# A change to a kernel

A Trainium2 kernel in Tile. Each change is traced through the code before it is run; then its result is given, and at the end why.

## The inputs

From the reference program:

~~~python
D_MODEL = 2048
BATCH = 1
SEQ = 512
DEPTH = 1
GRID_W = 64
CTX_LEN = 256
HEAD_DIM = 128
GDN_HEADS = 8
ATTN_HEADS = 8
KV_HEADS = 2
GQA_GROUP = ATTN_HEADS // KV_HEADS
GDN_WIDTH = GDN_HEADS * HEAD_DIM
ATTN_WIDTH = ATTN_HEADS * HEAD_DIM
KV_WIDTH = KV_HEADS * HEAD_DIM
MIX_WIDTH = GDN_WIDTH + ATTN_WIDTH
IN_COLS = 3 * GDN_WIDTH + GDN_WIDTH + 4 * GDN_HEADS + ATTN_WIDTH + 2 * KV_WIDTH + ATTN_WIDTH
CONV_K = 5
CHUNK = 64
Q_BLOCK = 128
ROPE_THETA = 10000.0
ROPE_HALF = HEAD_DIM // 4
EPS = 1e-6
kernel_name = 'hymba_style_gdn_gqa_diffusion_block'
_drawn_inputs = setup_inputs
def setup_inputs(seed: int = 0) -> dict:
    key = jax.random.key(seed)
    ks = jax.random.split(key, 16)
    nrm = jax.random.normal
    dt = jnp.exp(jax.random.uniform(ks[10], (DEPTH, 2, GDN_HEADS), minval=np.log(1e-3), maxval=np.log(1e-1)))
    return {
        'x': nrm(ks[0], (BATCH, SEQ, D_MODEL), jnp.float32),
        'c': nrm(ks[1], (BATCH, D_MODEL), jnp.float32),
        'ctx': nrm(ks[2], (BATCH, CTX_LEN, D_MODEL), jnp.float32),
        'c_ctx': nrm(ks[3], (D_MODEL,), jnp.float32),
        'w_ada': nrm(ks[4], (DEPTH, D_MODEL, 3 * D_MODEL), jnp.float32) * D_MODEL ** -0.5,
        'b_ada': nrm(ks[5], (DEPTH, 3 * D_MODEL), jnp.float32) * 0.02,
        'norm_w': 1.0 + 0.02 * nrm(ks[6], (DEPTH, D_MODEL), jnp.float32),
        'w_in': nrm(ks[7], (DEPTH, D_MODEL, IN_COLS), jnp.float32) * D_MODEL ** -0.5,
        'conv_w': nrm(ks[8], (DEPTH, CONV_K, 3 * GDN_WIDTH), jnp.float32) * CONV_K ** -0.5,
        'a_log': jnp.log(jax.random.uniform(ks[9], (DEPTH, 2, GDN_HEADS), minval=1.0, maxval=16.0)),
        'dt_bias': dt + jnp.log(-jnp.expm1(-dt)),
        'gdn_norm_w': 1.0 + 0.02 * nrm(ks[11], (DEPTH, HEAD_DIM), jnp.float32),
        'q_norm_w': 1.0 + 0.02 * nrm(ks[12], (DEPTH, HEAD_DIM), jnp.float32),
        'k_norm_w': 1.0 + 0.02 * nrm(ks[13], (DEPTH, HEAD_DIM), jnp.float32),
        'w_out': nrm(ks[14], (DEPTH, MIX_WIDTH, D_MODEL), jnp.float32) * MIX_WIDTH ** -0.5,
        'final_norm_w': 1.0 + 0.02 * nrm(ks[15], (D_MODEL,), jnp.float32),
    }
def setup_inputs(seed=0):
    import zlib
    import numpy as np
    out = dict(_drawn_inputs(seed))
    spreads = {}
    factors = {'b_ada': 3.036,
     'norm_w': 6.168,
     'gdn_norm_w': 8.0,
     'q_norm_w': 8.0,
     'k_norm_w': 8.0,
     'final_norm_w': 2.754}
    for name, (base, spread) in spreads.items():
        noise = np.random.default_rng([zlib.crc32(name.encode()), seed]).standard_normal(out[name].shape)
        drawn = base * np.exp(spread * noise) if base else spread * noise
        out[name] = __import__('jax').numpy.asarray(drawn.astype(out[name].dtype))
    for name, factor in factors.items():
        out[name] = (out[name] * factor).astype(out[name].dtype)
    return out
~~~

## The kernel

This version passes the check below. Parts that the changes do not touch are left out, as marked.

~~~python
from contextlib import ExitStack
import numpy as np
import concourse.bass as bass
import concourse.tile as tile
from concourse import mybir
F32 = mybir.dt.float32
F32R = mybir.dt.float32r
AF = mybir.ActivationFunctionType
ALU = mybir.AluOpType
AX = mybir.AxisListType
PS = bass.MemoryType.PSUM
DR = bass.MemoryType.DRAM
D = 2048
KT = D // 128
G_BUFS, C_BUFS, CA_BUFS = 1, 2, 1
QSPILL = 3
FK, FP, FS, FE, FV, FQ, FR = 6, 2, 10, 4, 4, 3, 3
GB, PB_, PR_ = 2, 3, 3
SEQ = 512
CTX = 256
NTOK = SEQ + CTX
NH = 8
EPS = 1e-6
NEG = -30000.0
COL_Q, COL_K, COL_V, COL_ZG = 0, 1024, 2048, 3072
COL_G, COL_QA, COL_KA, COL_VA, COL_ZA = 4096, 4128, 5152, 5408, 5664
def shape_constants():
# ... lines 28 to 46 left out
    half = 32
    inv = (np.float32(10000.0) ** (-np.arange(half, dtype=np.float32) / np.float32(half))).astype(np.float32)
    row = (pos // 64).astype(np.float32)
# ... lines 50 to 52 left out
    cc = np.stack([cos, cos], 2).reshape(SEQ, 128)
# ... lines 54 to 57 left out
def build(tc, a):
    nc = tc.nc
    V, S, G, T, SY = nc.vector, nc.scalar, nc.gpsimd, nc.tensor, nc.sync
# ... lines 61 to 63 left out
    def pool(name, bufs=1, **kw):
        return es.enter_context(tc.tile_pool(name=name, bufs=bufs, **kw))
    dram = pool("dram", 1, space=DR)
    cst = pool("cst", 1)
    wp = pool("wp", 1)
    PP = pool("psl", 2, space=PS)
# ... lines 70 to 80 left out
    ident, ones = cmain[:, 0:128], cmain[:, 128:256]
# ... lines 82 to 89 left out
    gsc = {}
    for nm in ("beta", "gcum", "negeg", "esuf"):
        gsc[nm] = cst.tile([128, 96], F32, name=nm)
    egl = cst.tile([128, 2, 96], F32, name="egl")
    scol = cst.tile([128, KT], F32, name="scol")
    cnt = [0]
    def split(raw, nm, lo_eng=None):
# ... lines 97 to 102 left out
        (lo_eng or G).tensor_tensor(out=lo, in0=raw, in1=hi, op=ALU.subtract)
        return hi, lo
    def wpiece(src, nm, shape, lo_eng=None):
        raw = wp.tile([128, 512], F32, tag="wraw", bufs=3, name=f"wraw_{nm}")
        v = raw
        if shape is not None:
            v = raw.rearrange("p (a b) -> p a b", b=shape)
        SY.dma_start(v, src)
        hi, lo = split(raw, nm, lo_eng)
        if shape is not None:
            hi = hi.rearrange("p (a b) -> p a b", b=shape)
            lo = lo.rearrange("p (a b) -> p a b", b=shape)
        return hi, lo
    def mm3(out, lh, ll, rh, rl, start, stop):
        T.matmul(out, lhsT=lh, rhs=rh, start=start, stop=False, skip_group_check=True)
        T.matmul(out, lhsT=lh, rhs=rl, start=False, stop=False, skip_group_check=True)
        T.matmul(out, lhsT=ll, rhs=rh, start=False, stop=stop, skip_group_check=True)
    def proj_tile(col, nm, pl, pc=None):
        for _ in proj_steps(col, nm, pl, pc):
            pass
    def proj_steps(col, nm, pl, pc=None):
        for kq in range(4):
            src = w_in[kq * 512:(kq + 1) * 512, col:col + 128].rearrange("(k p) c -> p k c", p=128)
            hi, lo = wpiece(src, f"{nm}_{kq}", 128)
            for k4 in range(4):
                k = kq * 4 + k4
                for lw, first, last in ((hi[:, k4], True, False), (lo[:, k4], False, True)):
                    for rt in ((hh, hl) if first else (hh,)):
                        st = k == 0 and first and rt is hh
                        sp = k == KT - 1 and last
# ... lines 133 to 139 stand in the diff
    PB = es_g.enter_context(tc.tile_pool(name="psb", bufs=1, space=PS))
    PQ = es_g.enter_context(tc.tile_pool(name="psq", bufs=1, space=PS))
    def gtile(shape, nm):
        return PG.tile(shape, F32, tag="g", name=nm)
    def stile(shape, nm, tag):
        return PQ.tile(shape, F32, tag=tag, name=nm)
    def conv(t, nm, pl, pc):
        n = SEQ + (CTX + 2 if pc is not None else 0)
        off = n - SEQ
        raw = next_craw()
        if pc is not None:
            S.copy(raw[:, 2:2 + CTX], pc)
        else:
            raw = raw[:, CTX + 2:]
        S.copy(raw[:, off + 2:off + 2 + SEQ], pl)
        acc = cvp.tile([128, 770], F32, tag="cacc", bufs=CA_BUFS, name=f"cacc_{nm}")
        acc = acc[:, :n]
        def w(j):
            return cvT[:, j * 24 + t:j * 24 + t + 1]
        S.activation(acc, raw[:, 0:n], AF.Copy, scale=w(0))
        for j in range(1, 5):
            V.scalar_tensor_tensor(out=acc, in0=raw[:, j:j + n], scalar=w(j), in1=acc,
                                   op0=ALU.mult, op1=ALU.add)
        e = raw[:, 2:]
        if pc is not None:
            S.activation(e[:, :CTX], acc[:, :CTX], AF.Tanh)
# ... lines 166 to 169 left out
        G.tensor_tensor(out=x, in0=x, in1=expo[p][:, :n], op=ALU.pow)
# ... lines 171 to 185 left out
    T.transpose(out=pv[:, 0:97], in_=vrow, identity=ident[:97, :97])
    T.transpose(out=pv[:, 128:248], in_=crow, identity=ident[:120, :120])
    V.tensor_copy(vT, pv[:, 0:97])
    V.tensor_scalar(out=cvT, in0=pv[:, 128:248], scalar1=0.5, scalar2=None, op0=ALU.mult)
# ... lines 190 to 193 left out
    V.tensor_scalar(out=sg, in0=sg, scalar1=0.5, scalar2=0.5, op0=ALU.mult, op1=ALU.add)
# ... lines 195 to 198 left out
    V.tensor_scalar(out=b1, in0=vT[:, 16:32], scalar1=1.0, scalar2=None, op0=ALU.add)
    def ada(k):
        ada_ps = gtile([128, 256], f"ada{k}")
        wt = None
        for kk in range(KT):
            if kk % 4 == 0:
                wt = p0.tile([128, 4, 2, 128], F32, tag="wada", bufs=4, name=f"wada{k}_{kk}")
                for s in range(2):
                    src = w_ada[kk * 128:(kk + 4) * 128, s * D + k * 128:s * D + (k + 1) * 128]
# ... lines 208 to 217 left out
        V.tensor_reduce(out=md, in_=tp.rearrange("p s (g m) -> p s m g", g=4)[:, :, 0:2], axis=AX.X, op=ALU.add)
        V.tensor_scalar(out=md[:, 0], in0=md[:, 0], scalar1=vT[:, k:k + 1], scalar2=None, op0=ALU.add)
        V.tensor_scalar(out=md[:, 1], in0=md[:, 1], scalar1=b1[:, k:k + 1], scalar2=vT[:, 48 + k:49 + k],
                        op0=ALU.add, op1=ALU.mult)
# ... lines 222 to 225 left out
    for t in range(6):
        src = a["ctx"][0, t * 128:(t + 1) * 128] if t < 2 else a["x"][0, (t - 2) * 128:(t - 1) * 128]
# ... lines 228 to 235 left out
        V.tensor_tensor(out=ssx[:, t:t + 1], in0=ssh[:, t, 0:1], in1=ssh[:, t, 1:2], op=ALU.add)
        V.tensor_scalar(out=ssx[:, t:t + 1], in0=ssx[:, t:t + 1], scalar1=1.0 / D, scalar2=EPS,
                        op0=ALU.mult, op1=ALU.add)
        power(ssx[:, t:t + 1], -0.5)
        V.tensor_scalar(out=xs[:, t], in0=xs[:, t], scalar1=ssx[:, t:t + 1], scalar2=None, op0=ALU.mult)
    wg = p0.tile([128, KT, 32], F32, name="wg")
    SY.dma_start(wg, w_in[:, COL_G:COL_G + 32].rearrange("(k p) c -> p k c", p=128))
    klat = PP.tile([128, SEQ], F32, tag="pl", name="klat0")
    qlat = stile([128, SEQ], "qlat0", "o")
    vlat = PP.tile([128, SEQ], F32, tag="pl", name="vlat0")
    cctx = PC.tile([128, 2, CTX], F32, tag="pc", name="cctx0")
    gps = PB.tile([128, 256], F32, tag="b", name="gps")
    for k in range(KT):
# ... lines 249 to 253 left out
            xt = stile([128, (t1 - t0) * 128], f"xt{k}_{m}", "ks"[m])
# ... lines 255 to 259 left out
        for m_, tsl in ((0, slice(CTX, NTOK)), (1, slice(0, CTX))):
            S.copy(hh[m_][:, k], hf[:, tsl])
            V.tensor_tensor(out=hl[m_][:, k], in0=hf[:, tsl], in1=hh[m_][:, k], op=ALU.subtract)
        for j in range(3):
            T.matmul(gps[32 * j:32 * j + 32], lhsT=wg[:, k], rhs=hf[:, 256 * j:256 * j + 256],
                     start=k == 0, stop=k == KT - 1, skip_group_check=True)
        src = w_in[k * 128:(k + 1) * 128, 0:3072].rearrange("p (s c) -> p s c", s=3)[:, :, 0:128]
        raw = wp.tile([128, 512], F32, tag="wraw", bufs=3, name=f"wraw0_{k}")
        hi = wp.tile([128, 512], F32R, tag="whi", bufs=3, name=f"whi0_{k}")
        lo = wp.tile([128, 512], F32R, tag="wlo", bufs=3, name=f"wlo0_{k}")
        SY.dma_start(raw[:, 0:384].rearrange("p (s c) -> p s c", s=3), src)
        S.copy(hi[:, :384], raw[:, :384])
        G.tensor_tensor(out=lo[:, :384], in0=raw[:, :384], in1=hi[:, :384], op=ALU.subtract)
        for s, pl, pcx in ((1, klat, 0), (2, vlat, 1), (0, qlat, None)):
            for lw, rt, fi, la in ((hi, hh, True, False), (hi, hl, False, False), (lo, hh, False, True)):
                lw = lw[:, s * 128:(s + 1) * 128]
                T.matmul(pl, lhsT=lw, rhs=rt[0][:, k], start=k == 0 and fi, stop=k == KT - 1 and la,
                         skip_group_check=True)
                if pcx is not None:
                    T.matmul(cctx[:, pcx], lhsT=lw, rhs=rt[1][:, k], start=k == 0 and fi and pcx == 0,
                             stop=k == KT - 1 and la, skip_group_check=True)
    es0.close()
    es1 = ExitStack()
    p1 = es1.enter_context(tc.tile_pool(name="p1", bufs=1, side="right", reuse_waits="tile"))
    ctri = p1.tile([128, 512], F32, name="ctri")
    tri = [ctri[:, i * 128:(i + 1) * 128] for i in range(4)]
    SY.dma_start(ctri, a["ctri"])
# ... lines 287 to 303 stand in the diff
    SY.dma_start(adt[:, 1], a["dt_bias"].rearrange("b d h -> b (d h)").to_broadcast([128, 16]))
    ep = p1.tile([128, 96], F32, name="ep")
# ... lines 306 to 335 stand in the diff
        cols = slice(h0 * 12, h1 * 12)
        z, u, s_, w_ = [t[:, cols] for t in (zg, ug, s_g, w_g)]
        gg = gg_[:, h0:h1]
        V.tensor_scalar(out=s_, in0=u, scalar1=2.0, scalar2=None, op0=ALU.add)
        V.reciprocal(s_, s_)
        mul(V, s_, s_, u)
        mul(V, w_, s_, s_)
        V.tensor_scalar(out=u, in0=w_, scalar1=1.0 / 17.0, scalar2=None, op0=ALU.mult)
        for d in (15, 13, 11, 9, 7, 5, 3):
            V.scalar_tensor_tensor(out=u, in0=u, scalar=1.0 / d, in1=w_, op0=ALU.add, op1=ALU.mult)
        V.scalar_tensor_tensor(out=u, in0=u, scalar=1.0, in1=s_, op0=ALU.add, op1=ALU.mult)
# ... lines 347 to 355 stand in the diff
                         skip_group_check=True)
        for hf_ in range(2):
            pr = slice(64 * hf_, 64 * hf_ + 64)
            T.matmul(gtot[hf_], lhsT=ones[pr], rhs=flat(gg)[pr], start=True, stop=True, skip_group_check=True)
        V.tensor_copy(gsc["gcum"][:, cols], gcp[:, 0])
        S.activation(gsc["negeg"][:, cols], gcp[:, 0], AF.Exp)
        S.activation(gsc["esuf"][:, cols], gcp[:, 1], AF.Exp)
# ... lines 363 to 368 stand in the diff
        egts = egts_[0:n]
        V.tensor_copy(gts, gtr)
# ... lines 371 to 377 stand in the diff
    for t in craw:
        for i in (0, CTX + 2, NTOK + 4):
            G.memset(t[:, i:i + 2], 0.0)
    ncraw = [0]
    def next_craw():
        ncraw[0] += 1
        return craw[ncraw[0] % 2]
# ... lines 385 to 393 stand in the diff
        silu(V, kq[:, 4:8, 64:128], x[:, 4:8], y[:, 4:8])
# ... lines 395 to 417 stand in the diff
        ss = gp.tile([128, 10], F32, tag="ss", bufs=2, name=f"ss{nm}")
        NT = gp.tile([128, 6, 64], F32, tag="NT", bufs=1, name=f"NT{nm}")
        jk = NT[:, 0:2].rearrange("p a b -> p (a b)")
        t1 = gtile([128, 4, 128], f"t1{nm}")
        t2 = gtile([128, 4, 128], f"t2{nm}")
        for p in range(4):
            T.transpose(out=t1[:, p], in_=kq[:, p], identity=ident)
# ... lines 425 to 435 stand in the diff
        S.copy(ktok[:, 0:2], t3)
        for p in range(2):
            S.activation(jk, t3[:, p], AF.Square, accum_out=ss[:, 8 + p:9 + p])
        sk = gp.tile([128, 6], F32, tag="sk", bufs=2, name=f"sk{nm}")
        sq = gp.tile([128, 4], F32, tag="sq", bufs=2, name=f"sq{nm}")
        V.tensor_scalar(out=sk[0:64, 2:6], in0=ss[0:64, 0:4], scalar1=EPS, scalar2=None, op0=ALU.add)
        V.tensor_scalar(out=sk[64:128, 2:6], in0=ss[64:128, 4:8], scalar1=EPS, scalar2=None, op0=ALU.add)
        V.tensor_scalar(out=sk[:, 0:2], in0=ss[:, 8:10], scalar1=EPS, scalar2=None, op0=ALU.add)
        V.tensor_scalar(out=sq[64:128], in0=ss[64:128, 0:4], scalar1=EPS, scalar2=EPS * 128.0,
                        op0=ALU.add, op1=ALU.mult)
        V.tensor_scalar(out=sq[0:64], in0=ss[0:64, 4:8], scalar1=EPS, scalar2=EPS * 128.0,
                        op0=ALU.add, op1=ALU.mult)
        rk2 = gp.tile([128, 6], F32, tag="rk2", bufs=2, name=f"rk2{nm}")
        vin = gp.tile([128, 6], F32, tag="vin", bufs=2, name=f"vin{nm}")
        V.reciprocal(rk2, sk)
        G.tensor_tensor(out=vin, in0=sk, in1=expo[0.5][:, :6], op=ALU.pow)
        cc = gp.tile([128, 2, 12], F32, tag="cc", bufs=2, name=f"cc{nm}")
        V.tensor_tensor(out=cc[:, 0].rearrange("p (v q) -> p v q", v=2),
                        in0=gsc["beta"][:, col].rearrange("p (v q) -> p v q", v=2),
                        in1=rk2.unsqueeze(1).to_broadcast([128, 2, 6]), op=ALU.mult)
        V.tensor_scalar(out=cc[:, 1], in0=cc[:, 0], scalar1=-1.0, scalar2=None, op0=ALU.mult)
        gr = gp.tile([128, 12, 64], F32, tag="gr", bufs=2, name=f"gr{nm}")
        for s in range(2):
            src = growd[s:s + 1, col].rearrange("s r t -> s (r t)").to_broadcast([64, 768])
            SY.dma_start(gr[64 * s:64 * s + 64].rearrange("p r t -> p (r t)"), src)
        V.tensor_tensor(out=gr, in0=gr, in1=gsc["gcum"][:, col].unsqueeze(2).to_broadcast([128, 12, 64]),
                        op=ALU.subtract)
        for v in range(2):
            V.tensor_tensor(out=gr[:, v * 6:v * 6 + 6], in0=gr[:, v * 6:v * 6 + 6],
                            in1=masks[v].unsqueeze(1).to_broadcast([128, 6, 64]), op=ALU.min)
        S.activation(gr, gr, AF.Exp)
        qe = gp.tile([128, 2, 4, 128], F32, tag="qe", bufs=2, name=f"qe{nm}")
        for s in range(2):
            src = egrowd[s:s + 1, col].rearrange("s (v q) t -> s v q t", v=2)
            for v in range(2):
                SY.dma_start(qe[:, v, :, 64 - 64 * s:128 - 64 * s], src[:, v, 2:6].to_broadcast([128, 4, 64]))
# ... lines 472 to 487 stand in the diff
        for s in range(2):
            pr = slice(64 * s, 64 * s + 64)
            for v in range(2):
                mul(V, IBv[pr, v, :, 64 - 64 * s:128 - 64 * s], gq[pr, :, 1], grv[pr, v, 2:6])
        AT = gr
# ... lines 493 to 498 stand in the diff
            for blk in range(2):
# ... lines 500 to 512 stand in the diff
            for blk in range(2):
                b, bi = half * 64 + blk * 32, half * 2 + blk
                cb = slice(blk * 32, blk * 32 + 32)
                for v in range(2):
                    src = AT[b:b + 32, v * 6:v * 6 + 6, cb] if v == half else NT[b:b + 32, :, cb]
                    SY.dma_start(nd[bi * 12 + v * 6:bi * 12 + v * 6 + 6].rearrange("w j i -> j w i"), src)
# ... lines 519 to 525 stand in the diff
                n = 15 - m
                tv = tm[:, :m * n].rearrange("w (j i) -> w j i", i=n)
                V.tensor_tensor(out=tv, in0=NE[:, 0:m, m:m + 1].to_broadcast([96, m, n]),
                                in1=NE[:, m:m + 1, m + 1:].to_broadcast([96, m, n]), op=ALU.mult)
                V.tensor_tensor(out=NE[:, 0:m, m + 1:], in0=NE[:, 0:m, m + 1:], in1=tv, op=ALU.add)
        nd2 = nd2s[h % 2]
# ... lines 532 to 537 stand in the diff
            SY.dma_start(DD[bi * 32:bi * 32 + 32], nd2[bi * 12:bi * 12 + 12].rearrange("w j i -> j w i"))
# ... lines 539 to 544 stand in the diff
                half, blk, b = bi // 2, bi % 2, bi * 32
                cb = slice(blk * 32, blk * 32 + 32)
# ... lines 547 to 552 stand in the diff
                b = bi * 32
                T.matmul(pxb[b:b + 32, w], lhsT=DT[b:b + 32, w], rhs=DD[b:b + 32, w],
                         start=True, stop=True, skip_group_check=True)
        V.copy_predicated(DD, m16.unsqueeze(1).to_broadcast([128, 12, 32]), pxb)
        V.transpose(out=flat3(DT), in_=flat3(DD))
        for bi in range(4):
            half, b = bi // 2, bi * 32
            for v in range(2):
                src = (DD if v == half else DT)[b:b + 32, v * 6:v * 6 + 6]
                dst = UU[b:b + 32, v * 6:v * 6 + 6, b:b + 32]
                if v == half:
                    S.copy(dst, src)
# ... lines 565 to 570 stand in the diff
                b = half * 64
                wf, wb = half * 6 + p, (1 - half) * 6 + p
                T.matmul(pxy[b + 32:b + 64, 0, p], lhsT=AT[b:b + 32, wf, 32:64], rhs=DT[b:b + 32, wf],
                         start=True, stop=True, skip_group_check=True)
# ... lines 575 to 580 stand in the diff
                for v in range(2):
                    i0, o0 = (b + 32, b) if v == half else (b, b + 32)
                    T.matmul(pxy[o0:o0 + 32, 1, p], lhsT=XT[i0:i0 + 32, p],
                             rhs=(DD if v == half else DT)[i0:i0 + 32, v * 6 + p],
                             start=True, stop=True, skip_group_check=True)
        for v in range(2):
            for half in range(2):
# ... lines 588 to 599 stand in the diff
            gcol = h * 12 + w
            lat = p >= 2
# ... lines 602 to 610 stand in the diff
                r = vtok[:, p]
            else:
                ka, kb = (kc[:, p, 0], kc[:, p, 1]) if not lat else (kq[:, p - 2, 0:64], kq[:, 9 - p, 64:128])
                T.matmul(ks[0:64], lhsT=ka, rhs=st[:, dt_], start=True, stop=True, skip_group_check=True)
                T.matmul(ks[64:128], lhsT=kb, rhs=st[:, db], start=True, stop=True, skip_group_check=True)
                if lat:
                    first = v == 0 and p == 2
                    T.matmul(o[0:64, p - 2], lhsT=qe[:, v, p - 2, 0:64], rhs=st[:, db], start=first, stop=False,
# ... lines 619 to 630 stand in the diff
                    pr = slice(64 * half, 64 * half + 64)
# ... lines 632 to 645 stand in the diff
        jk = oc[:, 0:2].rearrange("p c t -> p (c t)")
        for p in range(4):
            S.activation(jk, o[:, p], AF.Square, accum_out=ms[:, p:p + 1])
# ... lines 649 to 663 stand in the diff
    nd2s = [dram.tile([48, 32, 32], F32, name=f"nd2{i}") for i in range(2)]
    for t in nd2s:
        SY.dma_start(t, UUs[0][0:48, 0:8].rearrange("p a b -> p (a b)").rearrange("p (j i) -> p j i", i=32))
# ... lines 667 to 716 stand in the diff
    apm = es_a2.enter_context(tc.tile_pool(name="apm", bufs=1, reuse_waits="tile"))
    mh = [apm.tile([128, SEQ], F32R, name=f"mh{i}") for i in range(1)]
    ml = [apm.tile([128, SEQ], F32R, name=f"ml{i}") for i in range(1)]
    es_M = ExitStack()
    Mp = es_M.enter_context(tc.tile_pool(name="Mp", bufs=1, reuse_waits="tile"))
    M = [Mp.tile([128, SEQ], F32, name=f"M{i}") for i in range(16)]
    es_p = ExitStack()
    ap_ = es_p.enter_context(tc.tile_pool(name="ap", bufs=1, reuse_waits="tile"))
    apr = es_p.enter_context(tc.tile_pool(name="apr", bufs=1, side="right", reuse_waits="tile"))
    PSs = es_p.enter_context(tc.tile_pool(name="pss", bufs=1, space=PS, reuse_waits="tile"))
    PSt = es_p.enter_context(tc.tile_pool(name="pst", bufs=1, space=PS, reuse_waits="tile"))
    nw = ap_.tile([128, 2, 128], F32, name="nw")
    SY.dma_start(nw[:, 0], a["q_norm_w"].to_broadcast([128, 128]))
    SY.dma_start(nw[:, 1], a["k_norm_w"].to_broadcast([128, 128]))
    def swapped(x):
        return x.rearrange("p t (a s r) -> p (t a) s r", a=2, s=2)[:, :, ::-1]
    def rope_table(i, nm):
        rope = []
        for j in range(2):
            rt = ap_.tile([128, NTOK], F32, tag="kvch", bufs=2, name=f"rope{nm}{j}")[:, :512]
            SY.dma_start(rt, a["rope"][:, j * 512:j * 512 + 512])
            rope.append(rt.rearrange("p (t d) -> p t d", d=128))
        tb = ap_.tile([128, 2, 4, 128], F32, tag="tab", bufs=1, name=f"tab{nm}")
        wv = nw[:, i:i + 1]
        mul(V, tb[:, 0], rope[0], wv.to_broadcast([128, 4, 128]))
# ... lines 742 to 750 left out
        V.tensor_scalar(out=ss[:, :n], in0=ss[:, :n], scalar1=1.0 / 128.0, scalar2=EPS, op0=ALU.mult, op1=ALU.add)
        power(ss[:, :n], -0.5)
        V.tensor_tensor(out=out, in0=ps, in1=ss[:, :n].unsqueeze(2).to_broadcast([128, n, 128]), op=ALU.mult)
# ... lines 754 to 758 left out
        V.tensor_tensor(out=y, in0=y, in1=t2, op=ALU.add)
    def split_from(ps_ap, hi, lo):
        S.copy(hi, ps_ap)
        V.tensor_tensor(out=lo, in0=ps_ap, in1=hi, op=ALU.subtract)
# ... lines 763 to 828 left out
    def attn_scores(h, qp, qTh, qTl):
        kv = h // 4
# ... lines 831 to 837 left out
        for qi in range(2):
# ... lines 839 to 843 left out
            pr = ap_.tile([128, NTOK], F32, tag="pr", bufs=PR_, name=f"pr{nm}")
# ... lines 845 to 864 left out
    def attn_values(h, qp, pts):
        kv = h // 4
# ... lines 867 to 879 left out
        pl = PP.tile([128, SEQ], F32, tag="pl", name=f"zl{i}")
        yield from proj_steps((COL_ZG if i < 8 else COL_ZA - 1024) + i * 128, f"z{i}", pl)
        e = ap_.tile([128, SEQ], F32, tag="ze", bufs=2, name=f"ze{i}")
        S.activation(e, pl, AF.Tanh, scale=0.5)
# ... lines 884 to 895 left out
        pl = PP.tile([128, SEQ], F32, tag="pl", name=f"qal{h}")
# ... lines 897 to 901 left out
        for _ in range(2):
# ... lines 903 to 912 left out
    def gate_row(c):
# ... lines 914 to 922 left out
        pr = PP.tile([128, 512], F32, tag="pl", name=f"gater{c}")
        T.matmul(pr[0:32], lhsT=ones[:, 0:32], rhs=acc, start=True, stop=True)
        row = ap_.tile([128, 512], F32, tag="graw", bufs=GB, name=f"grow{c}")[0:1]
        SY.dma_start(row, a["b_ada"][:, cb])
        V.tensor_tensor(out=row, in0=row, in1=pr[0:1], op=ALU.add)
# ... lines 928 to 930 left out
    gen = fillers()
    nfill = [0]
    def fill(n):
        for _ in range(n):
            if next(gen, gen) is not gen:
                nfill[0] += 1
    with tc.manual_schedule(engines={mybir.EngineType.PE}):
# ... lines 938 to 940 left out
        for kv in range(2):
# ... lines 942 to 952 left out
        for h in range(NH):
            more = h + 1 < NH
            p0_ = attn_scores(h, 0, *qt)
# ... lines 956 to 979 left out
    mp = es_m.enter_context(tc.tile_pool(name="mp", bufs=1, side="right", reuse_waits="tile"))
    for i in range(16):
        if i >= 1:
            mh.append(mp.tile([128, SEQ], F32R, name=f"mh{i}"))
            ml.append(mp.tile([128, SEQ], F32R, name=f"ml{i}"))
        S.copy(mh[i], M[i])
        V.tensor_tensor(out=ml[i], in0=M[i], in1=mh[i], op=ALU.subtract)
    es_M.close()
    es_o = ExitStack()
    op_ = es_o.enter_context(tc.tile_pool(name="op", bufs=1, reuse_waits="tile"))
    PO = es_o.enter_context(tc.tile_pool(name="po", bufs=6, space=PS, reuse_waits="tile"))
# ... lines 991 to 1004 left out
        S.activation(tt, y, AF.Square, accum_out=fss[:, t, c:c + 1])
# ... lines 1006 to 1066 left out
~~~

## The check

Each version is built for the chip and then run in the instruction-level simulator with its race detector on. The run must end, and the outputs must be finite and agree with the reference within bounds. A version can fail by a data race, a semaphore race, a deadlock, NaN or inf, wrong values, a read of memory that it has not written, or a refusal by the build. The simulator fills memory that was never written with NaN and refuses most reads of bytes that still belong to an earlier tile. Tile gives a tile its slot at its first write; tiles of one tag take their slots in the order in which the code first writes them, while other ready work may be reordered; a deadlock over slots is found when the kernel is built.

## Change 1, to the kernel above

~~~diff
--- before.py
+++ after.py
@@ -133,7 +133,7 @@
                         T.matmul(pl, lhsT=lw, rhs=rt[0][:, k], start=st, stop=sp, skip_group_check=True)
                         if pc is not None:
                             T.matmul(pc, lhsT=lw, rhs=rt[1][:, k], start=st, stop=sp, skip_group_check=True)
-                yield
+                yield 3 * (SEQ if pc is None else SEQ + CTX)
     es_g = ExitStack()
     PC = es_g.enter_context(tc.tile_pool(name="psc", bufs=1, space=PS))
     PG = es_g.enter_context(tc.tile_pool(name="psg", bufs=1, space=PS))
@@ -287,17 +287,8 @@
     es1a = ExitStack()
     p1a = es1a.enter_context(tc.tile_pool(name="p1a", bufs=1, side="right", reuse_waits="tile"))
     gsb = p1a.tile([32, NTOK], F32, name="gsb")
-    for j in range(3):
-        V.tensor_copy(gsb[:, 256 * j:256 * j + 256], gps[32 * j:32 * j + 32])
     gso = p1a.tile([32, 6, 2, 64], F32, name="gso")
-    for lo_c, n in ((0, 4), (4, 8)):
-        v = gsb[:, lo_c * 64:(lo_c + n) * 64].rearrange("p (c t) -> p c t", t=64)
-        p_lo = 0 if n == 4 else 2
-        V.tensor_copy(gso[:, p_lo:p_lo + n // 2, 0], v[:, 0:n // 2])
-        V.tensor_copy(gso[:, p_lo:p_lo + n // 2, 1], v[:, n // 2:n][:, ::-1])
     gtp = gtile([128, 6, 32], "gtp")
-    for p in range(6):
-        T.transpose(out=gtp[:, p], in_=gso[:, p].rearrange("g h t -> g (h t)"), identity=ident[:32, :32])
     gx = p1a.tile([128, 2, 8, 2, 6], F32, name="gx")
     adt = p1a.tile([128, 2, 16], F32, name="adt")
     SY.dma_start(adt[:, 0], a["a_log"].rearrange("b d h -> b (d h)").to_broadcast([128, 16]))
@@ -306,30 +297,40 @@
     G.memset(ep, float(np.e))
     G.tensor_tensor(out=adt[:, 0], in0=ep[:, 0:16], in1=adt[:, 0], op=ALU.pow)
     adv = p1a.tile([128, 2, 8, 2, 6], F32, name="adv")
-    for hf_ in range(2):
-        pr = slice(64 * hf_, 64 * hf_ + 64)
-        for v in range(2):
-            d = v if hf_ == 0 else 1 - v
-            src = gtp[pr].rearrange("t p (k d h) -> t d k h p", k=2, d=2)[:, d]
-            V.tensor_copy(gx[pr, :, :, v], src)
-            s2 = adt[pr].rearrange("t k (d h) -> t d k h", d=2)[:, d].unsqueeze(3).to_broadcast([64, 2, 8, 6])
-            V.tensor_copy(adv[pr, :, :, v], s2)
     def flat(t):
         return t.rearrange("p h v q -> p (h v q)")
-    S.activation(gsc["beta"], flat(gx[:, 0]), AF.Tanh, scale=0.5)
-    V.tensor_scalar(out=gsc["beta"], in0=gsc["beta"], scalar1=0.5, scalar2=0.5, op0=ALU.mult, op1=ALU.add)
     growd = dram.tile([2, 96, 64], F32, name="growd")
     egrowd = dram.tile([2, 96, 64], F32, name="egrowd")
     zg, ug, ag, s_g, w_g = [p1.tile([128, 96], F32, name=i) for i in ("zg", "ug", "ag", "s_g", "w_g")]
     gg_ = p1.tile([128, 8, 2, 6], F32, name="gg_")
     gts_ = p1.tile([96, 128], F32, name="gts_")
     egts_ = p1.tile([96, 128], F32, name="egts_")
-    V.tensor_tensor(out=zg, in0=flat(gx[:, 1]), in1=flat(adv[:, 1]), op=ALU.add)
-    V.tensor_copy(ag, flat(adv[:, 0]))
-    V.scalar_tensor_tensor(out=ug, in0=zg, scalar=-1.0, in1=zg, op0=ALU.mult, op1=ALU.min)
-    for q_ in range(0, 96, 12):
-        G.tensor_tensor(out=ug[:, q_:q_ + 12], in0=ep[:, q_:q_ + 12], in1=ug[:, q_:q_ + 12], op=ALU.pow)
-    es1a.close()
+    def gates_in():
+        for j in range(3):
+            V.tensor_copy(gsb[:, 256 * j:256 * j + 256], gps[32 * j:32 * j + 32])
+        for lo_c, n in ((0, 4), (4, 8)):
+            v = gsb[:, lo_c * 64:(lo_c + n) * 64].rearrange("p (c t) -> p c t", t=64)
+            p_lo = 0 if n == 4 else 2
+            V.tensor_copy(gso[:, p_lo:p_lo + n // 2, 0], v[:, 0:n // 2])
+            V.tensor_copy(gso[:, p_lo:p_lo + n // 2, 1], v[:, n // 2:n][:, ::-1])
+        for p in range(6):
+            T.transpose(out=gtp[:, p], in_=gso[:, p].rearrange("g h t -> g (h t)"), identity=ident[:32, :32])
+        for hf_ in range(2):
+            pr = slice(64 * hf_, 64 * hf_ + 64)
+            for v in range(2):
+                d = v if hf_ == 0 else 1 - v
+                src = gtp[pr].rearrange("t p (k d h) -> t d k h p", k=2, d=2)[:, d]
+                V.tensor_copy(gx[pr, :, :, v], src)
+                s2 = adt[pr].rearrange("t k (d h) -> t d k h", d=2)[:, d].unsqueeze(3).to_broadcast([64, 2, 8, 6])
+                V.tensor_copy(adv[pr, :, :, v], s2)
+        S.activation(gsc["beta"], flat(gx[:, 0]), AF.Tanh, scale=0.5)
+        V.tensor_scalar(out=gsc["beta"], in0=gsc["beta"], scalar1=0.5, scalar2=0.5, op0=ALU.mult, op1=ALU.add)
+        V.tensor_tensor(out=zg, in0=flat(gx[:, 1]), in1=flat(adv[:, 1]), op=ALU.add)
+        V.tensor_copy(ag, flat(adv[:, 0]))
+        V.scalar_tensor_tensor(out=ug, in0=zg, scalar=-1.0, in1=zg, op0=ALU.mult, op1=ALU.min)
+        for q_ in range(0, 96, 12):
+            G.tensor_tensor(out=ug[:, q_:q_ + 12], in0=ep[:, q_:q_ + 12], in1=ug[:, q_:q_ + 12], op=ALU.pow)
+        es1a.close()
     def gates(h0, h1):
         n = (h1 - h0) * 12
         nm = f"_{h0}"
@@ -347,9 +348,10 @@
         V.tensor_scalar(out=u, in0=u, scalar1=2.0, scalar2=None, op0=ALU.mult)
         V.scalar_tensor_tensor(out=z, in0=z, scalar=0.0, in1=u, op0=ALU.max, op1=ALU.add)
         V.scalar_tensor_tensor(out=flat(gg), in0=z, scalar=-1.0, in1=ag[:, cols], op0=ALU.mult, op1=ALU.mult)
-        gcp = gtile([128, 2, n], "gcp" + nm)
-        gtot = [gtile([128, n], f"gtot{i}" + nm) for i in range(2)]
-        gcv = gcp.rearrange("p s (h v q) -> p s h v q", v=2, q=6)
+        yield
+        gcp = gtile([128, 4, n], "gcp" + nm)
+        gtot = [gcp[:, 2 + i] for i in range(2)]
+        gcv = gcp[:, 0:2].rearrange("p s (h v q) -> p s h v q", v=2, q=6)
         for v in range(2):
             for s in range(2):
                 T.matmul(gcv[:, s, :, v], lhsT=tri[2 * s + v], rhs=gg[:, :, v], start=True, stop=True,
@@ -363,6 +365,7 @@
         for hf_ in range(2):
             S.activation(egl[:, hf_, cols], gtot[hf_], AF.Exp)
         V.tensor_scalar(out=gsc["negeg"][:, cols], in0=gsc["negeg"][:, cols], scalar1=-1.0, scalar2=None, op0=ALU.mult)
+        yield
         gtr = gtile([n, 128], "gtr" + nm)
         T.transpose(out=gtr, in_=gsc["gcum"][:, cols], identity=ident)
         gts = gts_[0:n]
@@ -371,7 +374,6 @@
         S.activation(egts, gtr, AF.Exp)
         SY.dma_start(egrowd[:, cols].rearrange("s r t -> r s t"), egts.rearrange("r (s t) -> r s t", s=2))
         SY.dma_start(growd[:, cols].rearrange("s r t -> r s t"), gts.rearrange("r (s t) -> r s t", s=2))
-    gates(0, 1)
     es_c = ExitStack()
     cvp = es_c.enter_context(tc.tile_pool(name="cvp", bufs=1, reuse_waits="tile"))
     craw = [cvp.tile([128, 774], F32, name=f"craw{i}") for i in range(2)]
@@ -385,9 +387,14 @@
     qkp = es_g.enter_context(tc.tile_pool(name="qkp", bufs=1, reuse_waits="tile"))
     o_d = dram.tile([8, 128, SEQ], F32, name="o_d")
     grd = dram.tile([1, D], F32, name="grd")
+    kqs, kcs, vvs = {}, {}, {}
+    def kq_of(h):
+        if h not in kqs:
+            kqs[h] = qkp.tile([128, 8, 128], F32, tag="kq", bufs=3, name=f"kq{h}")
+        return kqs[h]
     def gdn_post_k(h, pl, pc):
-        kq = qkp.tile([128, 8, 128], F32, tag="kq", bufs=3, name=f"kq{h}")
-        kc = qkp.tile([128, 2, 2, 64], F32, tag="kc", bufs=2, name=f"kc{h}")
+        kq = kq_of(h)
+        kc = kcs[h] = qkp.tile([128, 2, 2, 64], F32, tag="kc", bufs=3, name=f"kc{h}")
         acc, e, off = conv(8 + h, f"k{h}", pl, pc)
         x, y = [t[:, off:off + SEQ].rearrange("p (c t) -> p c t", t=64) for t in (acc, e)]
         silu(V, kq[:, 0:4, 0:64], x[:, 0:4], y[:, 0:4])
@@ -395,23 +402,23 @@
         x, y = [t[:, 0:CTX].rearrange("p (c t) -> p c t", t=64) for t in (acc, e)]
         silu(V, kc[:, :, 0], x[:, 0:2], y[:, 0:2])
         silu(V, kc[:, :, 1], x[:, 2:4][:, ::-1], y[:, 2:4][:, ::-1])
-        return kq, kc
-    def gdn_post_q(h, kq, pl):
+    def gdn_post_q(h, pl):
+        kq = kq_of(h)
         acc, e, off = conv(h, f"q{h}", pl, None)
         x, y = [t[:, :SEQ].rearrange("p (c t) -> p c t", t=64) for t in (acc, e)]
         silu(V, kq[:, 0:4, 64:128], x[:, 0:4], y[:, 0:4])
         silu(V, kq[:, 4:8, 0:64], x[:, 4:8], y[:, 4:8])
     def gdn_post_v(h, pl, pc):
-        vv = qkp.tile([128, 6, 2, 64], F32, tag="vv", bufs=1, name=f"vv{h}")
+        vv = vvs[h] = qkp.tile([128, 6, 2, 64], F32, tag="vv", bufs=1, name=f"vv{h}")
         acc, e, off = conv(16 + h, f"v{h}", pl, pc)
         for p0_, n, o in ((2, 4, off), (0, 2, 0)):
             x, y = [t[:, o:o + n * 128].rearrange("p (c t) -> p c t", t=64) for t in (acc, e)]
             silu(V, vv[:, p0_:p0_ + n, 0], x[:, 0:n], y[:, 0:n])
             silu(V, vv[:, p0_:p0_ + n, 1], x[:, n:2 * n][:, ::-1], y[:, n:2 * n][:, ::-1])
-        return vv
-    mark = [None]
-    def gdn_prep(h, kq, kc, vv):
+    pres = {}
+    def gdn_prep(h):
         nm = f"h{h}"
+        kq, kc, vv = kqs[h], kcs[h], vvs[h]
         UU, IB = UUs[h % 2], IBs[h % 2]
         col = slice(h * 12, h * 12 + 12)
         ktok = gp.tile([128, 6, 128], F32, tag="ktok", bufs=2, name=f"ktok{nm}")
@@ -425,11 +432,13 @@
         S.copy(ktok[0:64, 2:6], t1[0:64])
         for p in range(4):
             S.activation(jk, t1[:, p], AF.Square, accum_out=ss[:, p:p + 1])
+        yield
         for p in range(4):
             T.transpose(out=t2[:, p], in_=kq[:, 7 - p], identity=ident)
         S.copy(ktok[64:128, 2:6], t2[64:128])
         for p in range(4):
             S.activation(jk, t2[:, p], AF.Square, accum_out=ss[:, 4 + p:5 + p])
+        yield
         t3 = gtile([128, 2, 128], f"t3{nm}")
         for p in range(2):
             T.transpose(out=t3[:, p], in_=kc[:, p].rearrange("c s t -> c (s t)"), identity=ident)
@@ -472,16 +481,12 @@
         for v in range(2):
             mul(G, qe[:, v, :, 64:128], kq[:, 0:4, 64:128], qe[:, v, :, 64:128])
             mul(G, qe[:, v, :, 0:64], kq[:, 4:8, 0:64][:, ::-1], qe[:, v, :, 0:64])
+        yield
         gq = gtile([128, 4, 2, 64], f"gq{nm}")
         for p in range(4):
             for s, c in ((0, p), (1, 7 - p)):
                 kv = kq[:, c].rearrange("p (s t) -> p s t", s=2)
                 T.matmul(gq[64 * s:64 * s + 64, p], lhsT=kv[:, s], rhs=kv if s == 0 else kv[:, ::-1],
-                         start=True, stop=True, skip_group_check=True)
-        gc = gtile([128, 2, 64], f"gc{nm}")
-        for p in range(2):
-            for s in range(2):
-                T.matmul(gc[64 * s:64 * s + 64, p], lhsT=kc[:, p, s], rhs=kc[:, p, s],
                          start=True, stop=True, skip_group_check=True)
         grv = gr.rearrange("p (v q) t -> p v q t", v=2)
         IBv = IB.rearrange("p (v q) t -> p v q t", v=2)
@@ -493,6 +498,13 @@
         V.tensor_tensor(out=gr, in0=gr, in1=cc[:, 1].unsqueeze(2).to_broadcast([128, 12, 64]), op=ALU.mult)
         for v in range(2):
             mul(V, grv[:, v, 2:6], gq[:, :, 0], grv[:, v, 2:6])
+        yield
+        gc = gtile([128, 2, 64], f"gc{nm}")
+        for p in range(2):
+            for s in range(2):
+                T.matmul(gc[64 * s:64 * s + 64, p], lhsT=kc[:, p, s], rhs=kc[:, p, s],
+                         start=True, stop=True, skip_group_check=True)
+        for v in range(2):
             mul(V, grv[:, v, 0:2], gc, grv[:, v, 0:2])
         for half in range(2):
             vb = 1 - half
@@ -500,13 +512,6 @@
                 b = half * 64 + blk * 32
                 V.transpose(out=NT[b:b + 32, :, blk * 32:blk * 32 + 32],
                             in_=AT[b:b + 32, vb * 6:vb * 6 + 6, blk * 32:blk * 32 + 32])
-        vtok = gp.tile([128, 6, 128], F32, tag="vtok", bufs=2, name=f"vtok{nm}")
-        for p0_, n in ((0, 2), (2, 4)):
-            tv_ = gtile([128, n, 128], f"tv{nm}_{p0_}")
-            for p in range(n):
-                T.transpose(out=tv_[:, p], in_=vv[:, p0_ + p].rearrange("c s t -> c (s t)"), identity=ident)
-            for p in range(n):
-                S.activation(vtok[:, p0_ + p], tv_[:, p], AF.Copy, scale=vin[:, p0_ + p:p0_ + p + 1])
         nd = dram.tile([48, 32, 32], F32, tag="nd", bufs=2, name=f"nd{nm}")
         NE = gp.tile([96, 16, 16], F32, tag="NE", bufs=1, name=f"NE{nm}")
         for half in range(2):
@@ -519,7 +524,7 @@
         for s in range(2):
             ds_ = slice(16 * s, 16 * s + 16)
             SY.dma_start(NE[48 * s:48 * s + 48], nd[:, ds_, ds_])
-        mark[0] = V.memset(NE.rearrange("w j i -> w (j i)")[:, 0:256:17], 1.0).ins
+        V.memset(NE.rearrange("w j i -> w (j i)")[:, 0:256:17], 1.0)
         tm = gp.tile([96, 64], F32, tag="tm", bufs=1, name=f"tm{nm}")
         with tc.high_priority(offset=1500):
             for m in range(14, 0, -1):
@@ -532,6 +537,14 @@
         for s in range(2):
             ds_ = slice(16 * s, 16 * s + 16)
             SY.dma_start(nd2[:, ds_, ds_], NE[48 * s:48 * s + 48])
+        vtok = gp.tile([128, 6, 128], F32, tag="vtok", bufs=2, name=f"vtok{nm}")
+        for p0_, n in ((0, 2), (2, 4)):
+            yield
+            tv_ = gtile([128, n, 128], f"tv{nm}_{p0_}")
+            for p in range(n):
+                T.transpose(out=tv_[:, p], in_=vv[:, p0_ + p].rearrange("c s t -> c (s t)"), identity=ident)
+            for p in range(n):
+                S.activation(vtok[:, p0_ + p], tv_[:, p], AF.Copy, scale=vin[:, p0_ + p:p0_ + p + 1])
         DD = gp.tile([128, 12, 32], F32, tag="DD", bufs=1, name=f"DD{nm}")
         DT = gp.tile([128, 12, 32], F32, tag="DT", bufs=1, name=f"DT{nm}")
         for bi in range(4):
@@ -539,6 +552,7 @@
         def flat3(t):
             return t.rearrange("p w i -> p (w i)")
         V.transpose(out=flat3(DT), in_=flat3(DD))
+        yield
         pxa = PB.tile([128, 12, 32], F32, tag="b", name=f"pxa{nm}")
         for w in range(12):
             for bi in range(4):
@@ -547,6 +561,7 @@
                 n_ = AT[b:b + 32, w, cb] if w // 6 == half else NT[b:b + 32, w % 6, cb]
                 T.matmul(pxa[b:b + 32, w], lhsT=n_, rhs=DT[b:b + 32, w], start=True, stop=True, skip_group_check=True)
         V.tensor_copy(DT, pxa)
+        yield
         pxb = PB.tile([128, 12, 32], F32, tag="b", name=f"pxb{nm}")
         for w in range(12):
             for bi in range(4):
@@ -565,6 +580,7 @@
                 else:
                     G.tensor_copy(dst, src)
         XT = gp.tile([128, 6, 32], F32, tag="XT", bufs=1, name=f"XT{nm}")
+        yield
         pxy = PB.tile([128, 2, 6, 32], F32, tag="b", name=f"pxy{nm}")
         for p in range(6):
             for half in range(2):
@@ -575,6 +591,7 @@
                 T.matmul(pxy[b:b + 32, 0, p], lhsT=AT[b + 32:b + 64, wb, 0:32], rhs=DD[b + 32:b + 64, wb],
                          start=True, stop=True, skip_group_check=True)
         V.tensor_copy(XT, pxy[:, 0])
+        yield
         for p in range(6):
             for half in range(2):
                 b = half * 64
@@ -588,12 +605,14 @@
                 b = half * 64
                 i0, o0 = (b + 32, b) if v == half else (b, b + 32)
                 V.tensor_copy(UU[o0:o0 + 32, v * 6:v * 6 + 6, i0:i0 + 32], pxy[o0:o0 + 32, 1])
-        return ktok, vtok, cc, sq, qe
-    def gdn_scan(h, kq, kc, ktok, vtok, cc, sq, qe):
+        pres[h] = ktok, vtok, cc, sq, qe
+    def gdn_scan(h):
         nm = f"h{h}"
+        kq, kc = kqs[h], kcs[h]
+        ktok, vtok, cc, sq, qe = pres[h]
         UU, IB = UUs[h % 2], IBs[h % 2]
         st = None
-        o = stile([128, 4, 128], f"o{nm}", "o")
+        o = None
         steps = [(0, 0), (0, 1), (1, 1), (1, 0)] + [(0, p) for p in range(2, 6)] + [(1, p) for p in range(5, 1, -1)]
         for si, (v, p) in enumerate(steps):
             w = v * 6 + p
@@ -602,9 +621,12 @@
             last = si == len(steps) - 1
             dt_, db = v, 1 - v
             if not last:
-                ke = gp.tile([128, 128], F32, tag="ke", bufs=3, name=f"ke{nm}_{si}")
-                G.tensor_scalar(out=ke, in0=ktok[:, p], scalar1=gsc["esuf"][:, gcol:gcol + 1], scalar2=None,
-                                op0=ALU.mult)
+                ke = gp.tile([128, 128], F32, tag="ke", bufs=2, name=f"ke{nm}_{si}")
+                with first_of_all():
+                    G.tensor_scalar(out=ke, in0=ktok[:, p], scalar1=gsc["esuf"][:, gcol:gcol + 1], scalar2=None,
+                                    op0=ALU.mult)
+            if lat and o is None:
+                o = stile([128, 4, 128], f"o{nm}", "o")
             bk = stile([128, 512], f"bk{nm}_{si}", "k")
             ks, tr, su1 = bk[:, 0:128], bk[:, 128:256], bk[:, 256:384]
             if si == 0:
@@ -619,12 +641,16 @@
                              skip_group_check=True)
                     T.matmul(o[64:128, p - 2], lhsT=qe[:, v, p - 2, 64:128], rhs=st[:, dt_], start=first, stop=False,
                              skip_group_check=True)
-                r = gp.tile([128, 128], F32, tag="r", bufs=2, name=f"r{nm}_{si}")
-                V.scalar_tensor_tensor(out=r, in0=ks, scalar=gsc["negeg"][:, gcol:gcol + 1], in1=vtok[:, p],
-                                       op0=ALU.mult, op1=ALU.add)
+                r = gp.tile([128, 128], F32, tag="r", bufs=1, name=f"r{nm}_{si}")
+                with first_of_all():
+                    V.scalar_tensor_tensor(out=r, in0=ks, scalar=gsc["negeg"][:, gcol:gcol + 1], in1=vtok[:, p],
+                                           op0=ALU.mult, op1=ALU.add)
+                yield F1
             T.matmul(tr, lhsT=UU[:, w], rhs=r, start=True, stop=True, skip_group_check=True)
             vn = gp.tile([128, 128], F32, tag="vn", bufs=2, name=f"vn{nm}_{si}")
-            S.activation(vn, tr, AF.Copy, scale=cc[:, 0, w:w + 1])
+            with first_of_all():
+                S.activation(vn, tr, AF.Copy, scale=cc[:, 0, w:w + 1])
+            yield F2
             if not last:
                 su0 = stile([128, 128], f"su{nm}_{si}", "s")
                 for half, su in ((0, su0), (1, su1)):
@@ -632,14 +658,16 @@
                     T.matmul(su, lhsT=ke[pr], rhs=vn[pr], start=True, stop=True, skip_group_check=True)
                 sn = gp.tile([128, 2, 128], F32, tag="st", bufs=2, name=f"st{nm}_{si}")
                 for half, d, su in ((0, dt_, su0), (1, db, su1)):
-                    if si == 0:
-                        V.tensor_copy(sn[:, d], su)
-                    else:
-                        V.scalar_tensor_tensor(out=sn[:, d], in0=st[:, d], scalar=egl[:, half, gcol:gcol + 1],
-                                               in1=su, op0=ALU.mult, op1=ALU.add)
+                    with first_of_all():
+                        if si == 0:
+                            V.tensor_copy(sn[:, d], su)
+                        else:
+                            V.scalar_tensor_tensor(out=sn[:, d], in0=st[:, d], scalar=egl[:, half, gcol:gcol + 1],
+                                                   in1=su, op0=ALU.mult, op1=ALU.add)
                 st = sn
             if lat:
                 T.matmul(o[:, p - 2], lhsT=IB[:, v * 4 + p - 2], rhs=vn, start=False, stop=v == 1, skip_group_check=True)
+            yield F3
         ms = gp.tile([128, 4], F32, tag="ms", bufs=2, name=f"ms{nm}")
         oc = gp.tile([128, 8, 64], F32, tag="oc", bufs=1, name=f"oc{nm}")
         on = gp.tile([128, 4, 128], F32, tag="on", bufs=1, name=f"on{nm}")
@@ -649,15 +677,24 @@
         V.scalar_tensor_tensor(out=ms, in0=ms, scalar=1.0 / 128.0, in1=sq, op0=ALU.mult, op1=ALU.add)
         power(ms, -0.5)
         V.tensor_tensor(out=on, in0=o, in1=ms.unsqueeze(2).to_broadcast([128, 4, 128]), op=ALU.mult)
+        yield None
         ot = stile([128, 4, 128], f"ot{nm}", "o")
         for p in range(4):
             T.transpose(out=ot[:, p], in_=on[:, p], identity=ident)
         S.activation(oc[:, 0:4], ot[:, :, 64:128], AF.Copy, scale=vT[:, 96:97])
         S.activation(oc[:, 4:8][:, ::-1], ot[:, :, 0:64], AF.Copy, scale=vT[:, 96:97])
         SY.dma_start(o_d[h], oc.rearrange("p c t -> p (c t)"))
-    kq, kc = gdn_post_k(0, klat, cctx[:, 0])
-    gdn_post_q(0, kq, qlat)
-    vv = gdn_post_v(0, vlat, cctx[:, 1])
+    F1, F2, F3 = 2600, 2900, 2900
+    PREP_AT = (0, 2, 4, 6, 9, 11, 13, 24, 26, 29, 31)
+    def first_of_all():
+        return tc.high_priority(offset=2500)
+    es_p0 = ExitStack()
+    es_p0.enter_context(tc.manual_schedule(engines={mybir.EngineType.PE}))
+    with first_of_all():
+        gates_in()
+    gdn_post_k(0, klat, cctx[:, 0])
+    gdn_post_q(0, qlat)
+    gdn_post_v(0, vlat, cctx[:, 1])
     gp = es_g.enter_context(tc.tile_pool(name="gp", bufs=1, reuse_waits="tile"))
     UUs = [gp.tile([128, 12, 128], F32, name="UU0")]
     G.memset(UUs[0], 0.0)
@@ -667,50 +704,117 @@
     IBs = [gp.tile([128, 8, 128], F32, name=f"IB{i}") for i in range(2)]
     for i in range(2):
         G.memset(IBs[i], 0.0)
-    for h in range(NH):
-        if h > 0:
-            pl = PP.tile([128, SEQ], F32, tag="pl", name=f"kl{h}")
-            pc = PC.tile([128, CTX], F32, tag="pc", name=f"kx{h}")
-            proj_tile(COL_K + h * 128, f"k{h}", pl, pc)
-            kq, kc = gdn_post_k(h, pl, pc)
-            pl = PP.tile([128, SEQ], F32, tag="pl", name=f"ql{h}")
-            proj_tile(COL_Q + h * 128, f"q{h}", pl)
-            gdn_post_q(h, kq, pl)
-            pl = PP.tile([128, SEQ], F32, tag="pl", name=f"vl{h}")
-            pc = PC.tile([128, CTX], F32, tag="pc", name=f"vx{h}")
-            proj_tile(COL_V + h * 128, f"v{h}", pl, pc)
-            vv = gdn_post_v(h, pl, pc)
-        pre = gdn_prep(h, kq, kc, vv)
-        if h == 0:
-            with tc.issue_after(mark[0]):
-                gates(1, NH)
-            es1.close()
-            es_u = ExitStack()
-            up = es_u.enter_context(tc.tile_pool(name="up", bufs=1, side="right", reuse_waits="tile"))
-            UUs.append(up.tile([128, 12, 128], F32, name="UU1"))
-            G.memset(UUs[1], 0.0)
-        gdn_scan(h, kq, kc, *pre)
     kvd = dram.tile([4, 128, NTOK], F32, name="kvd")
-    for i in range(4):
+    qad = dram.tile([QSPILL, 128, SEQ], F32, name="qad")
+    fed = set()
+    def feed_k(h):
+        pl = PP.tile([128, SEQ], F32, tag="pl", name=f"kl{h}")
+        pc = PC.tile([128, CTX], F32, tag="pc", name=f"kx{h}")
+        yield from proj_steps(COL_K + h * 128, f"k{h}", pl, pc)
+        gdn_post_k(h, pl, pc)
+    def feed_q(h):
+        pl = PP.tile([128, SEQ], F32, tag="pl", name=f"ql{h}")
+        yield from proj_steps(COL_Q + h * 128, f"q{h}", pl)
+        gdn_post_q(h, pl)
+    def feed_v(h):
+        pl = PP.tile([128, SEQ], F32, tag="pl", name=f"vl{h}")
+        pc = PC.tile([128, CTX], F32, tag="pc", name=f"vx{h}")
+        yield from proj_steps(COL_V + h * 128, f"v{h}", pl, pc)
+        gdn_post_v(h, pl, pc)
+        fed.add(h)
+    def feed_kva(i):
         pl = PP.tile([128, SEQ], F32, tag="pl", name=f"kvl{i}")
         pc = PC.tile([128, CTX], F32, tag="pc", name=f"kvx{i}")
-        proj_tile(COL_KA + i * 128, f"kv{i}", pl, pc)
+        yield from proj_steps(COL_KA + i * 128, f"kv{i}", pl, pc)
         tmp = next_craw()
-        S.copy(tmp[:, CTX:NTOK], pl)
-        S.copy(tmp[:, 0:CTX], pc)
-        SY.dma_start(kvd[i], tmp[:, :NTOK])
+        S.copy(tmp[:, 2:2 + CTX], pc)
+        S.copy(tmp[:, CTX + 4:NTOK + 4], pl)
+        SY.dma_start(kvd[i, :, 0:CTX], tmp[:, 2:2 + CTX])
+        SY.dma_start(kvd[i, :, CTX:NTOK], tmp[:, CTX + 4:NTOK + 4])
+    def feed_qa(h):
+        pl = PP.tile([128, SEQ], F32, tag="pl", name=f"qal{h}")
+        yield from proj_steps(COL_QA + h * 128, f"qa{h}", pl)
+        tmp = next_craw()
+        S.copy(tmp[:, CTX + 4:NTOK + 4], pl)
+        SY.dma_start(qad[h], tmp[:, CTX + 4:NTOK + 4])
+    def feeding():
+        yield from feed_q(1)
+        yield from feed_k(1)
+        yield from feed_v(1)
+        for i in range(2):
+            yield from feed_kva(i)
+        for h in range(2, NH):
+            yield from feed_k(h)
+            yield from feed_q(h)
+            yield from feed_v(h)
+        for i in range(2, 4):
+            yield from feed_kva(i)
+        for h in range(QSPILL):
+            yield from feed_qa(h)
+    feed = feeding()
+    debt = [0]
+    def pull(n):
+        debt[0] += n
+        while debt[0] > 0:
+            c = next(feed, None)
+            if c is None:
+                debt[0] = 0
+                return
+            debt[0] -= c
+    def run(gen, *pulls):
+        for n in pulls:
+            pull(n)
+            if next(gen, gen) is gen:
+                return
+        for _ in gen:
+            pull(2000)
+    g0, g1 = gates(0, 1), gates(1, NH)
+    pull(1500)
+    with first_of_all():
+        next(g0, None)
+    pull(16000)
+    with first_of_all():
+        next(g0, None)
+    pull(3000)
+    with first_of_all():
+        next(g0, None)
+    prep = gdn_prep(0)
+    for n in (3000, 5500, 5500, 4000, 12000, 4000):
+        pull(n)
+        next(prep, None)
+    run(g1, 5000, 9000, 3000)
+    es1.close()
+    es_u = ExitStack()
+    up = es_u.enter_context(tc.tile_pool(name="up", bufs=1, side="right", reuse_waits="tile"))
+    UUs.append(up.tile([128, 12, 128], F32, name="UU1"))
+    G.memset(UUs[1], 0.0)
+    run(prep, 4000, 24000, 4000, 5000, 4000)
+    tail = None
+    for h in range(NH):
+        while h + 1 < NH and h + 1 not in fed:
+            pull(1)
+        scan = gdn_scan(h)
+        prep = gdn_prep(h + 1) if h + 1 < NH else iter(())
+        slot = 0
+        for n in scan:
+            if n is None:
+                break
+            pull(n)
+            if slot in PREP_AT:
+                next(prep, None)
+            if slot == 6 and tail is not None:
+                next(tail, None)
+            slot += 1
+        for _ in prep:
+            pull(3000)
+        tail = scan
+    pull(12000)
+    next(tail, None)
+    for _ in feed:
+        pass
+    es_p0.close()
     es_u.close()
     es_hc.close()
-    def proj_qa(h):
-        pl = PP.tile([128, SEQ], F32, tag="pl", name=f"qal{h}")
-        proj_tile(COL_QA + h * 128, f"qa{h}", pl)
-        return pl
-    qad = dram.tile([QSPILL, 128, SEQ], F32, name="qad")
-    for h in range(QSPILL):
-        pl = proj_qa(h)
-        tmp = next_craw()
-        S.copy(tmp[:, :SEQ], pl)
-        SY.dma_start(qad[h], tmp[:, :SEQ])
     es_g.close()
     es_c.close()
     es_a2 = ExitStack()
~~~

### Trace

1. The hunks, in order.
- `proj_steps` yields 1536 or 2304 per k step.
- The `gsb`, `gso`, `gtp`, `gx`, `adv`, `zg`, `ug` work and `es1a.close()` move into `gates_in`.
- `gates` becomes a generator. `gcp` grows to [128, 4, n], and `gtot[i]` becomes `gcp[:, 2 + i]` instead of its own "g" tile.
- `kq`, `kc`, `vv` go through dicts; "kc" goes from 2 to 3 buffers.
- `gdn_prep` gets ten yields; `gc` moves behind the readers of `gq`; the `tv_` transposes move later; `mark` goes.
- `gdn_scan`: "ke" 3 to 2, "r" 2 to 1, `o` is created at the first latent step, and `ot` follows `yield None`.
- The driver puts TensorE under `manual_schedule` and interleaves projections, gates, prep and scan. The `kvd` and `qad` spills use new columns of `craw`; `issue_after` and `proj_qa` go.

2. Size and flags of `gcp`. For n = 84 it holds 4 × 84 × 4 = 1344 bytes, for n = 12 it holds 192; both lie in one 2 KiB bank. All six matmuls have `start=True, stop=True`. A start clears bits, not data, and nothing accumulates, so the earlier columns survive.

3. Do the two `gtot` matmuls collide? The line is `T.matmul(gtot[hf_], lhsT=ones[pr], rhs=flat(gg)[pr], start=True, stop=True, ...)`.
- `hf_ = 0`: operands on partitions 0–63, output `gcp[:, 2]`, partitions 0–127.
- `hf_ = 1`: operands on partitions 64–127, output `gcp[:, 3]`, partitions 0–127.
The operands' start partition picks the row tile, so these are row tiles 0 and 64 of one tiling mode. They now write the same bank on all four quadrants, one directly after the other.
The Trainium skill, "PSUM — Partial Sum Buffer", states that different row tiles may not access one bank at the same time, that software must synchronise them, and that such a pair in one bank and quadrant raises the collision error. The Trainium skill, "TensorE: Matmul & The Clock Gate", states that matmuls start and end in program order, but that those on different row groups run concurrently, a few ns apart. Order therefore does not prevent overlap.
Tile gives two TensorE instructions queue order only. Before the change each `gtot` was its own tile of tag "g", so the two either sat in different banks or the second waited for the release of the first. That wait is gone. Both matmuls need only `gg` and `ones`, and no other engine's work on `gcp` is traced between them, so no wait separates them. The first reader, `V.tensor_copy(gsc["gcum"][:, cols], gcp[:, 0])`, comes after both. This is a bank conflict, met at the second `next(g0, None)`.

4. Feed positions. The `yield` sits in the `k4` loop, so a projection has 16 steps: q costs 24576, k and v cost 36864. q1 ends at 24576, k1 at 61440, v1 at 98304, the two kva at 172032, k2 at 208896, v2 at 270336.
The pulls before `run(g1, ...)` add to 1500 + 16000 + 3000 + 34000 = 54500; `g1` brings 71500; `run(prep, ...)` brings 112500. A scan yields 2 + 11 × 3 = 35 times, slots 0–34, pulling 5800 + 11 × 8400 = 98200. Prep needs 11 calls of `next`, and `PREP_AT` has 11 entries, the last at 31.

5. Can "vv" with one buffer block in-order TensorE? `vv0` is last read by the second `tv_` group at the seventh `next`, position 75500. `gdn_post_v(1)` is traced past 98304, so later.
Scan 0 ends at 210700. The `while` then pulls to 270337, tracing `gdn_post_v(2)` after prep(1) read `vv1` at slots 11 and 13. Scan 1 reaches 368537, short of 368640, so `vv3` is written only at the start of h = 2. The margin of 103 recurs for each later head, because the `while` resets the position. No write precedes its predecessor's last read.

6. "kq" and "kc" with three buffers. `kq2` is written at 208896, inside scan 0; even with heads 0, 1, 2 all counted live, three slots serve. In scan 1, `kq3` takes the slot of `kq0`, whose readers ended with scan 0. `kq1` is first written by `gdn_post_q(1)` through `kq_of`, and its other halves by `gdn_post_k(1)`, both before prep(1).

7. Tag "g". The traced order is `gtp`, `gcp_0`, `gtr_0`, `t1`, `t2`, `t3`, `gq`, `gc`, `tv_` (0), `gcp_1`, `gtr_1`, `tv_` (2). Every reader of each tile is traced before the next tile's first write. The readers of `gq` need `gr`, which needs `gtr_0` and `t3`, both earlier on TensorE. No cycle forms.

8. Tag "o". Slots fall as si 0: 0–1, si 1: 2–4, si 2: 5–7, si 3: 8–10. The tail writes `ot` of the previous head at slot 6, and the new `o` is first written at si 4, after slot 10. The old `o` was last read by the `on` multiply before `yield None`. Head 7's tail runs at the final `next(tail, None)`. `oc` and `on` are consumed by the tail long before the next scan's end rewrites them.

9. "r" and "ke". `r` of step si is read only by the `tr` matmul of that step, before the next `ks` matmul. `ke` is read by the `su` matmuls of its own step. One and two slots suffice.

10. First reads. `gates_in` writes `zg`, `ug`, `ag` and beta before `g0`. `g1` finishes at its third `next`, before prep(1) and before `es1.close()`. `pres[h]` is set by prep's last call, before scan h first runs. `UUs[1]` is cleared before prep(1).

11. The `craw` pads are columns 0–1, 258–259 and 772–773. The spills write `2:258` and `260:772`, the same ranges `conv` fills, so the zeros stay for later convolutions. `craw` is a fixed pair of tiles with tracked read and write dependencies, which order the spill DMA before the next copy.

12. Space. "kc" gains 1024 bytes per partition; "ke" and "r" lose 512 each, a net of zero. `p1a` now overlaps `cvp` and `qkp` but still closes before `gp` opens. PSUM gains no tag. Whether the left-out lines still call `proj_qa` cannot be seen.

13. Weighing. The slot orders of steps 5 to 9 close without a cycle, and steps 10 to 12 show no unwritten read or growth, so the build should succeed. The one fault is step 3: two row tiles writing one bank back to back with nothing between them. It is present on every schedule, since TensorE order is fixed, and it comes early, in the gates of head 0. The forecast is a PSUM bank conflict reported as a data race.

Verdict before the run: it fails with a data race (chance of passing: 27 in 100).

### Result

The version failed with a data race.

~~~text
PsumBankConflict: PSUM bank conflict (core 0): PE WRITE(gcp_0_1635) and the earlier PE WRITE(gcp_0_1635) both use PSUM bank 3, partitions 0-31, and nothing orders them: the earlier instruction is PE instruction #721 and engine PE is only synchronized with PE instructions through #716. PSUM collision: two Tensor Engine matmuls from different row tiles (stationary operands at SBUF partitions 0 and 64, tiling mode 64x128) write the same PSUM bank quadrant (partitions 0-127 and 0-127) without ordering. The PE array runs different row tiles of one tiling mode concurrently; on trn2 this is NRT error 1004 (PSUM_COLLISION) at 4 or more fp32 columns per matmul and silently wrong sums at 1-2 columns.
Prior Instruction I-1640 :  PE Matmult out=[dt.float32@gcp_0_1635_set+24:[[48, 128], [1, 12]]] in=[dt.float32@gg__1452_set:[[96, 64], [1, 12]], dt.float32@cmain_77_set+128:[[416, 64], [1, 128]]] start_tensor_calc=True stop_tensor_calc=True tile_size=(64, 128) tile_position=(0, 0) 
Current Instruction I-1641 :  PE Matmult out=[dt.float32@gcp_0_1635_set+36:[[48, 128], [1, 12]]] in=[dt.float32@gg__1452_set+6144:[[96, 64], [1, 12]], dt.float32@cmain_77_set+26752:[[416, 64], [1, 128]]] start_tensor_calc=True stop_tensor_calc=True tile_size=(64, 128) tile_position=(64, 0)  update:S[PE_49]+=6
~~~

## Trying a fix

Step 3 found this: PE #721 is the `hf_ = 1` matmul (row tile 64, offset 36), PE #720 its predecessor (row tile 0, offset 24), both in `gcp_0_1635`, bank 3. A wait between them repairs this; tracing the ScalarE read of `gtot[0]` there supplies it.

~~~diff
--- before.py
+++ after.py
@@ -360,9 +360,8 @@
             pr = slice(64 * hf_, 64 * hf_ + 64)
             T.matmul(gtot[hf_], lhsT=ones[pr], rhs=flat(gg)[pr], start=True, stop=True, skip_group_check=True)
+            S.activation(egl[:, hf_, cols], gtot[hf_], AF.Exp)
         V.tensor_copy(gsc["gcum"][:, cols], gcp[:, 0])
         S.activation(gsc["negeg"][:, cols], gcp[:, 0], AF.Exp)
         S.activation(gsc["esuf"][:, cols], gcp[:, 1], AF.Exp)
-        for hf_ in range(2):
-            S.activation(egl[:, hf_, cols], gtot[hf_], AF.Exp)
         V.tensor_scalar(out=gsc["negeg"][:, cols], in0=gsc["negeg"][:, cols], scalar1=-1.0, scalar2=None, op0=ALU.mult)
         yield
~~~

The `Exp` of `gtot[0]` waits for the first matmul, and the second, on another engine in the same bank of the same tile, waits for that `Exp`. Columns and the single "g" slot stay as they are; ScalarE needs nothing later from TensorE, so no cycle forms. The risks are a tracker that compares columns rather than banks, and a later fault in the interleaved driver that the early stop hid. Chance of passing: 77 in 100.

The patched version passed the check.

The run confirms that the fault is gone and no slot cycle formed; it settles nothing about the chip. The patch cures it: the second total waits for the `Exp` of the first, with one `gcp` tile kept. "PE #721 is the `hf_ = 1` matmul" is wrong: the message says "the earlier instruction is PE instruction #721", so #721 is `hf_ = 0`, and no #720 is printed. No tracker or driver fault appeared.

## Why change 1 failed

The Trainium skill, "PSUM — Partial Sum Buffer", gives the deciding rule: different row tiles must not access one bank quadrant at once, and software must order them.

Before the change each `gtot` was its own tile in the one slot of tag "g" (`bufs=1`), so the second waited for the first's release.

A chip would be harmed too (not run): 12 fp32 columns exceed the 4 at which error 1004 was measured.

The trace in hindsight. Step 3 decided it, with the right pair and place. Of its two cases for the kernel before the change, the wait is the one that applied, since tag "g" has one slot.
Step 4 holds: prep runs through ten yields, so it needs eleven calls, and the trailing `for _ in prep` finds nothing left.
Step 5 holds: `run` pulls before each step, and both generators end on their last listed pull. The last `vv0` read falls at 75500, and the total is 112500.
Its margin of 103 holds too: the overshoot to 272640 stays in `debt` as a negative balance, so scan 1 ends at 270337 + 98200 = 368537, short of 368640.
Step 12 left `proj_qa` open; the build accepted the version, and the patched version passed.

To carry over. When separate PSUM tiles are merged into slices of one tile, check the operand start partitions of every matmul that writes it. Two matmuls from different row tiles of one tiling mode writing the same bank quadrant with no wait or explicit drain between them collide, even in disjoint columns.
